# A change to a kernel

A Trainium2 kernel in Tile for eight cores. Each change is traced through the code before it is run; then its result is given, and at the end why.

## The inputs

From the reference program:

~~~python
D_MODEL = 1024
BATCH = 1
SEQ = 128
DEPTH = 1
DEC_BATCH = 1
DEC_SEQ = 1024
PAST_LEN = 128
GRID_W = 64
N_FOURIER_GROUPS = 4
FOURIER_GROUP = D_MODEL // 8
D_FOURIER = N_FOURIER_GROUPS * FOURIER_GROUP
N_HEADS = 8
QK_NOPE = D_MODEL // 16
QK_ROPE = D_MODEL // 32
V_DIM = D_MODEL // 16
Q_RANK = D_MODEL // 4
KV_RANK = D_MODEL // 8
D_ATTN = N_HEADS * V_DIM
ROPE_THETA = 10000.0
EPS = 1e-6
Q_BLOCK = 128
SPLITS = (D_FOURIER, D_FOURIER, Q_RANK, KV_RANK, QK_ROPE, D_ATTN, D_MODEL, D_MODEL)
D_IN = 2 * D_FOURIER + Q_RANK + KV_RANK + QK_ROPE + D_ATTN + 2 * D_MODEL
kernel_name = 'fnet_mla_gated_hybrid_dit_step'
_drawn_inputs = setup_float32
def setup_float32(seed: int = 0) -> dict:
    key = jax.random.key(0)
    ks = jax.random.split(key, 20)
    f32 = jnp.float32
    def nrm(k, shape, scale=1.0):
        return jax.random.normal(k, shape, dtype=f32) * scale
    return {
        'x_prompt': nrm(ks[0], (BATCH, SEQ, D_MODEL)),
        'x_sample': nrm(ks[1], (DEC_BATCH, DEC_SEQ, D_MODEL)),
        'cache_ckv': nrm(ks[2], (DEC_BATCH, DEPTH, PAST_LEN, KV_RANK)),
        'cache_krope': nrm(ks[3], (DEC_BATCH, DEPTH, PAST_LEN, QK_ROPE)),
        'c': nrm(ks[4], (DEC_BATCH, D_MODEL)),
        'c_ctx': nrm(ks[5], (D_MODEL,)),
        'w_ada': nrm(ks[6], (DEPTH, D_MODEL, 3 * D_MODEL), 0.5 * D_MODEL ** -0.5),
        'b_ada': nrm(ks[7], (DEPTH, 3 * D_MODEL), 0.02),
        'w_in': nrm(ks[8], (DEPTH, D_MODEL, D_IN), D_MODEL ** -0.5),
        'q_norm_g': 1.0 + nrm(ks[9], (DEPTH, Q_RANK), 0.02),
        'w_uq': nrm(ks[10], (DEPTH, Q_RANK, N_HEADS * (QK_NOPE + QK_ROPE)), Q_RANK ** -0.5),
        'kv_norm_g': 1.0 + nrm(ks[11], (DEPTH, KV_RANK), 0.02),
        'w_ukv': nrm(ks[12], (DEPTH, KV_RANK, N_HEADS * (QK_NOPE + V_DIM)), KV_RANK ** -0.5),
        'w_f_out': nrm(ks[13], (DEPTH, D_FOURIER, D_MODEL), D_FOURIER ** -0.5),
        'w_a_out': nrm(ks[14], (DEPTH, D_ATTN, D_MODEL), D_ATTN ** -0.5),
        'w_out': nrm(ks[15], (DEPTH, D_MODEL, D_MODEL), D_MODEL ** -0.5),
        'final_norm_g': 1.0 + nrm(ks[16], (D_MODEL,), 0.02),
    }
def setup_float32(seed=0):
    import zlib
    import numpy as np
    out = dict(_drawn_inputs(seed))
    spreads = {}
    factors = {'cache_ckv': 8.0,
     'cache_krope': 8.0,
     'q_norm_g': 8.0,
     'w_uq': 3.951,
     'final_norm_g': 2.857}
    for name, (base, spread) in spreads.items():
        noise = np.random.default_rng([zlib.crc32(name.encode()), seed]).standard_normal(out[name].shape)
        drawn = base * np.exp(spread * noise) if base else spread * noise
        out[name] = __import__('jax').numpy.asarray(drawn.astype(out[name].dtype))
    for name, factor in factors.items():
        out[name] = (out[name] * factor).astype(out[name].dtype)
    return out
def setup_inputs():
    return {k: jnp.asarray(v).astype(jnp.bfloat16) for k, v in setup_float32(0).items()}
~~~

## The kernel

This version passes the check below. Parts that the changes do not touch are left out, as marked.

~~~python
import numpy as np
import concourse.bass as bass
import concourse.tile as tile
from concourse import mybir
from concourse.libnrt import PhysicalAddress
from concourse.kernels.custom_comms.operand import get_peer_info
ALLC = ("core_a", "core_b", "hbm")
G = [list(range(8))]
F32 = mybir.dt.float32
F16 = mybir.dt.float16
BF = mybir.dt.bfloat16
AF = mybir.ActivationFunctionType
ALU = mybir.AluOpType
EPS = 1e-6
QSCALE = 96.0 ** -0.5
def input_shard_spec():
    return {
        "x_prompt": (None, ALLC, None),
        "x_sample": (None, ALLC, None),
        "w_ada": (None, None, ALLC),
        "b_ada": (None, ALLC),
        "w_ukv": (None, None, ("core_a", "core_b")),
    }
def _tables():
    f16 = np.float16
    ident = np.eye(128)
# ... lines 27 to 53 left out
    pr = np.zeros((2, 128, 2, 64), f16)
# ... lines 55 to 74 left out
def _chip(arm):
    base = arm.logical - arm.logical % 8
    cores = [PhysicalAddress(arm.pa.node_id, arm.pa.rid, pnc) for pnc in range(8)]
    return arm.logical % 8, {q.to_logical() - base: q for q in cores}
def kernel(tc, ins, outs):
# ... lines 80 to 84 left out
    V, A, P, T = nc.vector, nc.scalar, nc.gpsimd, nc.tensor
    from contextlib import ExitStack
    with ExitStack() as st:
        sb = st.enter_context(tc.sbuf_pool(name="sb", bufs=1))
# ... lines 89 to 92 left out
        po = st.enter_context(tc.psum_pool(name="po", bufs=1))
        st.enter_context(tc.manual_schedule())
        def mm(dt=F32, n=512):
            return pmm.tile([128, n], dt, name="mm", tag="mm")
        def m2(dt=F32, n=512):
            return psm.tile([128, n], dt, name="m2", tag="ps")
        def pi(ap):
            return ap.rearrange("q (p i) -> q p i", p=2)
        def ip(ap):
            return ap.rearrange("q (i p) -> q p i", p=2)
        modA = sb.tile([128, 8, 6], F32, name="modA")
        ckvA = sb.tile([128, 8, 144], F16, name="ckvA")
        K = [sb.tile([128, 8, 144], F16, name=f"K{a}") for a in range(2)]
        Kc = [sb.tile([128, 128], F16, name=f"Kc{a}") for a in range(2)]
        Qs = sb.tile([128, 2, 8, 64], F16, name="Qs")
        Qp = sb.tile([128, 2, 8, 8], F16, name="Qp")
        uR = sb.tile([128, 8, 144], BF, name="uR")
        XR = sb.tile([128, 8, 144], BF, name="XR")
        H = sb.tile([128, 2, 8, 160], F16, name="H")
        Mr = sb.tile([128, 8, 144], BF, name="Mr")
        yA = [sb.tile([128, 8, 256], BF, name=f"yA{h}") for h in range(4)]
        yP = sb.tile([128, 8, 65], F32, name="yP")
        xpA = sb.tile([16, 8, 128], BF, name="xpA")
        mgpA = sb.tile([128, 8, 8, 16], BF, name="mgpA")
        hT = H[:, 0]
        cc = st.enter_context(tc.collective(replica_groups=G, shared_outs=[xpA[:], modA[:], ckvA[:], K[0][0:96], K[1][0:96], Qs[0:96], Qp[0:96], uR[:], XR[:], H[:, 1], Mr[:], mgpA[:], *[t[:] for t in yA], yP[:]], sems=19))
        S = list(cc.sems)
        def gather(out, in_, pat, a2a=False):
            s = S.pop(0)
            inc = cc.remote_dma_broadcast_einops(out, in_, remote_sem=s, **({"rearrange": pat} if a2a else {"repeat": pat}))
            cc.wait_inc(s, inc, acquire=[out])
        def to_peer(out, in_):
            s = S.pop(0)
            for arm in tc.SwitchCoreId([mybir.EngineType.Pool], n=128):
                r, chip = _chip(arm)
                i = get_peer_info(arm.pa, chip[r ^ 1])
                cc.remote_dma(out, in_, remote_sem=s, pid=i.peer_pid, routing_id=i.peer_routing_id, dma_engine_mask=i.peer_dma_mask)
                cc.wait_inc(s, bin(i.peer_dma_mask).count("1"), acquire=[out])
        def to_root(first, pairs):
            ss_ = [S.pop(0) for _ in range(1 + len(pairs))]
            for arm in tc.SwitchCoreId([mybir.EngineType.Pool], n=128):
                r, chip = _chip(arm)
                i = get_peer_info(arm.pa, chip[0])
                mask = {n: bin(get_peer_info(q, chip[0]).peer_dma_mask).count("1") for n, q in chip.items()}
                for k, (s, (out, in_)) in enumerate(zip(ss_, [first] + pairs)):
                    if r or k == 0:
                        cc.remote_dma(out[:, r, :], in_, remote_sem=s, pid=i.peer_pid, routing_id=i.peer_routing_id, dma_engine_mask=i.peer_dma_mask)
                    if r == 0:
                        cc.wait_inc(s, sum(c for n, c in mask.items() if n or k == 0), acquire=[out])
        hist = []
        def sync_dep(a, b):
            tc.add_manual_dep(a.ins, b.ins.name, mybir.DependencyInfo(mybir.DependencyClass.Sync, mybir.DependencyReason.DATA), reason="pace")
        def load(out, in_, lag=2, after=None):
            d = nc.sync.dma_start(out=out, in_=in_)
            if lag and len(hist) >= lag:
                sync_dep(d, hist[-lag])
            if after is not None:
                sync_dep(d, after)
            hist.append(d)
        winv = ins["w_in"][0].rearrange("(k p) n -> p k n", p=128)
        def wtile(name, n, tag=None):
            return sb.tile([128, 8, n], BF, name=name, tag=tag or name)
        xt = sb.tile([128, 1024], BF, name="xt")
        xp = sb.tile([128, 128], BF, name="xp")
        cs = sb.tile([128, 2, 8], BF, name="cs")
        wada = sb.tile([128, 8, 384], BF, name="wada", tag="wada")
        bada = sb.tile([128, 3], BF, name="bada")
        cst = sb.tile([128, 512], F16, name="cst")
# ... lines 161 to 170 left out
        ident, dftc = cst[:, 0:128], cst[:, 256:512]
        wlr = wtile("wlr", 416)
        load(wlr[:, 0:4, :], winv[:, 0:4, 1024:1440], 0)
        pid = nc.sync.partition_id()
        par = nc.sync.snap(pid % 2)
        onc = sb.tile([128, 2, 128], BF, name="onc")
        wrm = sb.tile([128, 512], BF, name="wrm")
        epsT = sb.tile([128, 1], F32, name="epsT")
        ss = sb.tile([128, 2], F32, name="ss")
        nm = sb.tile([128, 138], F16, name="nm")
        nmv = nm[:, 0:10].rearrange("p (a c) -> p a c", a=2)
        Vt = sb.tile([128, 10, 2, 65], BF, name="Vt")
        V.memset(wrm[:], 1.0)
        V.memset(epsT[:], EPS)
        blk = sb.tile([128, 128], F32, name="blk")
        P.memset(blk[:], 1.0)
        for base, a, b in ((0, -8, 1), (7, 8, -1)):
            P.affine_select(blk[:].rearrange("p (g i) -> p g i", i=8), blk[:].rearrange("p (g i) -> p g i", i=8), pattern=[[a, 16], [0, 8]], compare_op=ALU.is_ge, fill=0.0, base=base, channel_multiplier=b)
        P.memset(H[:, 0, :, 144:160], 0.0)
        P.memset(yP[:], 0.0)
        kr0 = sb.tile([128, 144], F16, name="kr0", tag="kr0")
        onp = sb.tile([128, 2, 64], F16, name="onp")
        c16 = sb.tile([128, 256], F16, name="c16")
        P.memset(kr0[0:96], 0.0)
        P.memset(onp[0:64], 0.0)
        P.memset(c16[:, 160:256], 0.0)
        def warm(n):
            pw_ = po.tile([128, 512], F32, name="pwarm", tag="pr")
            for _ in range(n):
                T.matmul(pw_[:], wrm[:, 0:128], wrm[:], start=True, stop=True)
        warm(8)
        ex = sb.tile([128, 2, 8], F32, name="ex")
        A.activation(ex[:], cs[:], AF.Exp, scale=-1.0)
        V.tensor_scalar(ex[:], ex[:], 1.0, None, ALU.add)
        V.reciprocal(ex[:], ex[:])
        sc16 = sb.tile([128, 8, 2], F16, name="sc16")
        V.tensor_tensor(sc16[:].rearrange("p k c -> p c k"), ex[:], cs[:], ALU.mult)
        V.memset(onc[:, 0], 1.0 / 128)
        V.memset(onc[:, 1], 1.0 / 256)
# ... lines 210 to 212 left out
        def rows(t, v):
            ap = t[96:97] if v else t[96:128]
            if len(ap.shape) > 2:
                ap = ap.rearrange("p r c -> p (r c)") if len(ap.shape) == 3 else ap.rearrange("p a r c -> p (a r c)")
            P.memset(ap.bitcast(F32), one2 if v else 0.0)
# ... lines 218 to 221 left out
        junk = sb.tile([128, 1024], BF, name="junk")
        rs = sb.tile([128, 2], F32, name="rs")
        A.activation(junk[:, 0:128], xp[:], AF.Square, accum_out=ss[:, 1:2])
        A.activation(junk[:], xt[:], AF.Square, accum_out=ss[:, 0:1])
        rsa = A.activation(rs[:, 0:1], ss[:, 0:1], AF.Ln, scale=1.0 / 1024, bias=epsT[:])
        A.activation(rs[:, 0:1], rs[:, 0:1], AF.Exp, scale=-0.5)
        xhp = sb.tile([128, 128], F16, name="xhp")
        pss = pst.tile([128, 512], F32, name="pss", tag="s2")
        T.matmul(pss[:, 0:1], blk[:], ss[:, 1:2], start=True, stop=True)
        A.activation(rs[:, 1:2], pss[:, 0:1], AF.Ln, scale=1.0 / 1024, bias=epsT[:])
        A.activation(rs[:, 1:2], rs[:, 1:2], AF.Exp, scale=-0.5)
        pa = mm()
        for kh in range(2):
# ... lines 235 to 239 left out
        mods = sb.tile([128, 3, 2], F32, name="mods")
        madd = V.tensor_tensor(mods[:], pa[:, 0:6].rearrange("p (i c) -> p i c", c=2), bada[:].unsqueeze(2).broadcast_to([128, 3, 2]), ALU.add)
        gather(modA[:], mods[:].rearrange("p i c -> p (i c)"), "R p f -> S p R f")
        xh = sb.tile([128, 1024], F16, name="xh", tag="xh")
        for h in range(2):
            V.tensor_scalar(xh[:, 512 * h:512 * h + 512], xt[:, 512 * h:512 * h + 512], rs[:, 0:1], None, ALU.mult)
        rs_t = sb.tile([128, 153], F32, name="rs_t")
        load(wlr[:, 4:8, :], winv[:, 4:8, 1024:1440], 0, rsa)
        load(rs_t[:], rs_d[bass.ds(pid, 1)].rearrange("a p c -> (a p) c"), 0)
        rope, sg, sel = rs_t[:, 0:144], rs_t[:, 144:145], rs_t[:, 145:153]
        kg = sb.tile([128, 3], BF, name="kg")
        nc.sync.dma_start(out=kg[:, 0:1], in_=ins["kv_norm_g"][0].rearrange("(k p) -> p k", p=128))
        nc.sync.dma_start(out=kg[:, 1:3], in_=ins["q_norm_g"][0].rearrange("(k p) -> p k", p=128))
        wu = wtile("wu", 512)
        def load_w(t, c0, lag=2, step=None, after=None, hs=(0, 1)):
            for h in hs:
                if step is None:
                    src = winv[:, :, c0 + 256 * h:c0 + 256 * h + 256]
                else:
                    src = winv[:, :, bass.ds(nc.sync.snap(par * step + c0 + 256 * h), 256)]
                load(t[:, :, 256 * h:256 * h + 256], src, lag, after)
        load_w(wu, 0, 0, None, None, (0,))
        wuq = sb.tile([128, 2, 8, 96], BF, name="wuq", tag="wuq")
# ... lines 263 to 265 left out
        tab = sb.tile([128, 2432], F16, name="tab")
# ... lines 267 to 270 left out
        wfa = sb.tile([128, 4, 1024], BF, name="wfa")
        def load_fa(name):
            nc.sync.dma_start(out=wfa[:], in_=ins[name][0].rearrange("(k p) n -> p k n", p=128))
        gB = sb.tile([128, 1024], BF, name="gB", tag="wada")
        wop = sb.tile([128, 8, 128], BF, name="wop", tag="wlr")
        xps = sb.tile([16, 8, 128], BF, name="xps", tag="wuq")
        xpc = sb.tile([128, 128], BF, name="xpc")
        gPo = sb.tile([128, 128], BF, name="gPo")
        wo = sb.tile([128, 8, 1024], BF, name="wo")
        wov = ins["w_out"][0].rearrange("(k p) n -> p k n", p=128)
        pts = []
        for h in range(2):
# ... lines 283 to 285 left out
            for k in range(4):
                d0 = (2 * k + h) * 128
                T.transpose(pv[:, k, :], xh[:, d0:d0 + 128], ident)
        ptp = pst.tile([128, 1024], F16, name="ptp", tag="s2")
        V.tensor_scalar(xhp[:], xp[:], rs[:, 1:2], None, ALU.mult)
        T.transpose(ptp[:, 0:128], xhp[:], ident)
        warm(4)
        mv = modA[:].rearrange("p r (i c) -> p (r i) c", c=2)
        sc1 = sb.tile([128, 8, 2], F32, name="sc1")
        V.tensor_scalar(sc1[:], mv[:, 8:16, :], 1.0, None, ALU.add)
        tpm = sb.tile([128, 8, 16], F32, name="tpm", tag="tpm")
        V.tensor_tensor(tpm[:], ptp[:, 0:128].rearrange("q (t k) -> q k t", k=8), sc1[:, :, 1:2].broadcast_to([128, 8, 16]), ALU.mult)
        V.tensor_tensor(hT[:, :, 128:144].rearrange("q k (p i) -> q k p i", p=2), tpm[:].rearrange("q k (i p) -> q k p i", p=2),
                        mv[:, 0:8, 1:2].unsqueeze(3).broadcast_to([128, 8, 2, 8]), ALU.add)
        for kk in range(8):
            pv = pts[kk % 2][:, kk // 2]
            if kk % 2 == 0:
                hv = V.tensor_scalar(pi(hT[:, kk, 0:128]), ip(pv), sc1[:, kk, 0:1], mv[:, kk, 0:1], ALU.mult, ALU.add)
            else:
                A.activation(pi(hT[:, kk, 0:128]), ip(pv), AF.Identity, scale=sc1[:, kk, 0:1], bias=mv[:, kk, 0:1])
        gBc = sb.tile([128, 8, 128], F16, name="gBc", tag="gBc")
        gRow = sb.tile([128, 1024], F16, name="gRow", tag="xh")
        def g_bc(h):
            P.tensor_scalar(gBc[:, 4 * h:4 * h + 4], mv[:, 16 + 4 * h:20 + 4 * h, 0:1].broadcast_to([128, 4, 128]), 0.5, None, ALU.mult)
        g_bc(0)
        load_w(wz, 512, 0, 928, hv, (0,))
        cch = sb.tile([128, 160], BF, name="cch")
        nc.sync.dma_start(out=cch[:, 0:128], in_=ins["cache_ckv"][0, 0])
        nc.sync.dma_start(out=cch[:, 128:160], in_=ins["cache_krope"][0, 0])
        wukv = sb.tile([128, 2, 128], BF, name="wukv")
        nc.sync.dma_start(out=wukv[:], in_=ins["w_ukv"][0].rearrange("p (a e) -> p a e", a=2))
        nc.sync.dma_start(out=cst[:, 256:512], in_=cst_d[:, 256:512])
        to_peer(H[:, 1], H[:, 0])
        g_bc(1)
        wr = sb.tile([128, 2, 8, 128], BF, name="wr")
        for (d, s) in ((104, 64), (120, 80)):
            P.tensor_copy(wr[:, :, :, d:d + 8], wuq[:, :, :, s:s + 8])
        kgf = sb.tile([128, 3], F32, name="kgf")
        wkv = sb.tile([128, 2, 2, 64], BF, name="wkv")
        wk_ap = wkv[:, 0].rearrange("c a e -> c (a e)")
        wv_ap = wkv[:, 1].rearrange("c a e -> c (a e)")
        cT = sb.tile([128, 128], F16, name="cT")
        pl = m2()
        pk = m2()
        KO = (1, 0, 3, 2, 5, 4, 7, 6)
        for k in KO:
# ... lines 332 to 335 left out
        sq = sb.tile([128, 432], BF, name="sq")
        A.activation(sq[:, 144:432], pl[:, 144:432], AF.Square)
        A.activation(sq[:, 0:144], pl[:, 0:144], AF.Square)
        krs = sb.tile([32, 144], F16, name="krs")
        kt1 = sb.tile([32, 144], F32, name="kt1")
        kt2 = sb.tile([32, 144], F32, name="kt2")
        V.tensor_copy(kr0[96:128], pk[96:128, 0:144])
        V.tensor_copy(kgf[:], kg[:])
        V.tensor_tensor(kt1[:], pk[96:128, 0:144], rope[0:32, :], ALU.mult)
        uS = sb.tile([128, 4, 2, 144], BF, name="uS")
        def u_part(h, pu=None, ts=(0, 1)):
            pu = mm() if pu is None else pu
            for t in ts:
                g = 2 * h + t
                for k in range(8):
                    T.matmul(pu[:, t * 144:(t + 1) * 144], wu[:, k, g * 128:(g + 1) * 128], hT[:, k, 0:144], start=(k == 0), stop=(k == 7))
            return pu
        def u_evac(h, pu):
            A.copy(uS[:, 2 * h:2 * h + 2, 0, :], pu[:, 0:288].rearrange("p (a c) -> p a c", a=2))
        def u_dup(h):
            P.tensor_copy(uS[:, 2 * h:2 * h + 2, 1, :], uS[:, 2 * h:2 * h + 2, 0, :])
        pn = pst.tile([128, 512], F32, name="pn", tag="s2")
        pn2 = m2()
        pr_ = pst.tile([128, 512], F32, name="pr_", tag="s2")
        T.matmul(pn[:, 144:288], onc[:, 1], sq[:, 144:288], start=True, stop=False)
        T.matmul(pn[:, 144:288], onc[:, 1], sq[:, 288:432], start=False, stop=True)
        T.matmul(pn2[:, 0:144], onc[:, 0], sq[:, 0:144], start=True, stop=True)
        pu0 = u_part(0)
        T.matmul(pr_[:, 0:144], cst[:, 128:256], kr0[:], start=True, stop=True)
        pgr = []
        def g_row(h):
            pgr.append(m2())
            for k in range(4):
                T.matmul(pgr[h][:, k * 128:(k + 1) * 128], gBc[:, 4 * h + k, :], ident, start=True, stop=True)
        g_row(0)
        rl = sb.tile([128, 288], F32, name="rl", tag="rl")
        A.activation(rl[:, 144:288], pn[:, 144:288], AF.Ln, bias=epsT[:])
        A.activation(rl[:, 144:288], rl[:, 144:288], AF.Exp, scale=-0.5)
        A.activation(rl[:, 0:144], pn2[:, 0:144], AF.Ln, bias=epsT[:])
        A.activation(rl[:, 0:144], rl[:, 0:144], AF.Exp, scale=-0.5)
        for (d, s) in ((96, 72), (112, 88)):
            A.activation(wr[:, :, :, d:d + 8], wuq[:, :, :, s:s + 8], AF.Copy, scale=-1.0)
        u_evac(0, pu0)
        A.preload_act_table_set("exp_and_others")
        ckvn = sb.tile([128, 144], F16, name="ckvn")
        cqn = sb.tile([128, 2, 144], F16, name="cqn")
        for t in range(2):
            V.scalar_tensor_tensor(cqn[:, t, :], pl[:, 144 * (t + 1):144 * (t + 2)], kgf[:, t + 1:t + 2], rl[:, 144:288], ALU.mult, ALU.mult)
        for h in range(2):
            V.tensor_copy(wr[:, :, 4 * h:4 * h + 4, 0:96], wuq[:, :, 4 * h:4 * h + 4, :])
        kvn = V.scalar_tensor_tensor(ckvn[:], pl[:, 0:144], kgf[:, 0:1], rl[:, 0:144], ALU.mult, ALU.mult)
        V.tensor_tensor(kt2[:], pr_[0:32, 0:144], rope[32:64, :], ALU.mult)
        krl = V.tensor_tensor(krs[:], kt1[:], kt2[:], ALU.add)
        gather(ckvA[:], ckvn[:], "R q c -> S q R c")
        gather(K[0][64:96], krs[:], "R q c -> S q R c")
# ... lines 391 to 393 left out
        qs = sb.tile([96, 8, 2, 64], F16, name="qs")
        qsp = sb.tile([96, 8, 2, 8], F16, name="qsp")
        def sp(ap):
            return ap[:, :, 0:128].rearrange("q a (p i) -> q a p i", p=2)
        def prm(ap):
            return ap[:, :, 128:144].rearrange("q a (p i) -> q a p i", p=2)
        pqs = []
        for j in range(4):
            pq = mm() if j == 0 else (pst.tile([128, 512], F32, name="pq", tag="s2") if j < 3 else m2())
# ... lines 403 to 407 left out
        qts = [sb.tile([128, 2, 144], F16, name=f"qt{j}") for j in range(4)]
        qt2 = [sb.tile([96, 2, 144], F16, name=f"qu{j}") for j in range(4)]
        def q_mult(j):
            V.tensor_tensor(qts[j][64:128], pqs[j][64:128], rope[64:128, :].unsqueeze(1).broadcast_to([64, 2, 144]), ALU.mult)
        qlast = [None]
        def q_rest(j):
            qo = qs[:, 2 * j:2 * j + 2].rearrange("q p a i -> q a p i")
            qpo = qsp[:, 2 * j:2 * j + 2].rearrange("q p a i -> q a p i")
            (A.copy, P.tensor_copy, A.copy, V.tensor_copy)[j](qt2[j][64:96], qts[j][96:128])
            A.activation(qo[0:64], sp(pqs[j][0:64]), AF.Copy, scale=QSCALE)
            A.activation(qpo[0:64], prm(pqs[j][0:64]), AF.Copy, scale=QSCALE)
            qlast[:] = [V.tensor_tensor(qo[64:96], sp(qts[j][64:96]), sp(qt2[j][64:96]), ALU.add)]
            P.tensor_tensor(qpo[64:96], prm(qts[j][64:96]), prm(qt2[j][64:96]), ALU.add)
        q_mult(0)
        for j in range(4):
# ... lines 423 to 434 left out
            load_fa("w_f_out")
        with cmp.Else():
            load_fa("w_a_out")
        for h in range(4):
            load(wo[:, 2 * h:2 * h + 2, :], wov[:, 2 * h:2 * h + 2, :])
        load(wop[:], ins["w_out"][0].rearrange("(k p) (r n) -> r p k n", p=128, r=8)[bass.ds(pid, 1)].rearrange("a p k n -> (a p) k n"))
        load(gPo[:], ins["final_norm_g"].rearrange("(r n) -> r n", r=8)[bass.ds(pid, 1)].broadcast_to([128, 128]))
        load(gB[:], ins["final_norm_g"][:].unsqueeze(0).broadcast_to([128, 1024]))
        gather(Qs[0:96], qs[:], "R q S a i -> S q a R i", a2a=True)
        gather(Qp[0:96], qsp[:], "R q S a i -> S q a R i", a2a=True)
        gPc = sb.tile([128, 8], F32, name="gPc")
        gps = sb.tile([128, 1], F32, name="gps")
        sz = sb.tile([128, 4, 2, 144], BF, name="sz")
        tg = sb.tile([128, 8, 2, 144], F16, name="tg")
        hx = [H[:, :, k, 0:144] for k in range(8)]
        def fillers():
            for g in range(4):
                pz = mm()
                for k in range(8):
                    if k == 4:
                        yield
                    T.matmul(pz[:, 0:288], wz[:, k, g * 128:(g + 1) * 128], hx[k], start=(k == 0), stop=(k == 7))
                tz = wk.tile([128, 288], F32, name="tz")
                A.activation(tz[:], pz[:, 0:288], AF.Tanh, scale=0.5)
                zc = wk.tile([128, 288], BF, name="zc")
                A.copy(zc[:], pz[:, 0:288])
                P.tensor_scalar(tz[:], tz[:], 1.0, None, ALU.add)
                P.tensor_tensor(sz[:, g].rearrange("p o c -> p (o c)"), tz[:], zc[:], ALU.mult)
                yield
            for g in range(8):
                pg = mm()
                for k in range(8):
                    if k == 4:
                        yield
                    T.matmul(pg[:, 0:288], wg[g // 4][:, k, (g % 4) * 128:(g % 4 + 1) * 128], hx[k], start=(k == 0), stop=(k == 7))
                A.activation(tg[:, g].rearrange("p o c -> p (o c)"), pg[:, 0:288], AF.Tanh, scale=0.5)
                yield
        fl = fillers()
        def half(n=1):
            for _ in range(n):
                next(fl, None)
        def fill(n=1):
            half(2 * n)
        ckf = ckvA[:].rearrange("c r i -> c (r i)")
        def k_mm(n):
            pkk = m2() if n else pst.tile([128, 512], F32, name="pkk", tag="s2")
            T.matmul(pkk[:, 0:384], wk_ap, ckf[:, n * 384:(n + 1) * 384], start=True, stop=True)
            return pkk
        def k_ev(n, pkk):
            for a in range(2):
                dst, src = K[a][0:64].rearrange("c r i -> c (r i)")[:, n * 384:(n + 1) * 384], pkk[64 * a:64 * a + 64, 0:384]
                (A.copy if n == 1 else V.tensor_copy)(dst, src)
        fill(1)
        A.copy(gRow[:, 0:512], pgr[0][:])
        A.copy(gRow[:, 512:1024], pgr[1][:])
        half(1)
        pc = po.tile([128, 256], F16, name="pc", tag="pr")
        T.transpose(pc[:, 0:128], c16[:, 0:128], ident)
        T.transpose(pc[:, 128:256], c16[:, 128:256], ident)
        V.tensor_copy(cT[:], pc[:, 0:128])
        V.tensor_copy(wkv[:].rearrange("c t a e -> c a t e"), wukv[:].rearrange("c a (t e) -> c a t e", t=2))
        cp = sb.tile([128, 8, 8, 2], F16, name="cp")
# ... lines 497 to 501 left out
        pkc = pst.tile([128, 512], F32, name="pkc", tag="s2")
# ... lines 503 to 505 left out
        for a in range(2):
            A.copy(Kc[a][64:96, :], pc[0:32, 128:256])
        k_ev(2, k_mm(2))
        fill(1)
        kp = [sb.tile([128, 8, 8, 2], F16, name=f"kp{a}") for a in range(2)]
# ... lines 511 to 513 left out
        for n in range(0, 10, 4):
            pvv = pst.tile([128, 512], F32, name="pvv", tag="s2") if n < 8 else po.tile([128, 512], F32, name="pvv", tag="pr")
            m = min(4, 10 - n)
            for t in range(m):
                T.matmul(pvv[:, t * 128:(t + 1) * 128], vs[n + t], wv_ap, start=True, stop=True)
            A.copy(Vt[:, n:n + m, :, 0:64], pvv[:, 0:m * 128].rearrange("p (t a e) -> p t a e", t=m, a=2))
        Xs = sb.tile([128, 8, 144], BF, name="Xs")
        Xv = Xs[:].rearrange("c (i b) (o t) -> c i b o t", b=2, o=2)
        on = sb.tile([128, 4, 2, 64], F16, name="on")
        QA = [Qs[:, a].rearrange("q r i -> q (r i)") for a in range(2)]
        QP = [Qp[:, a].rearrange("q r i -> q (r i)") for a in range(2)]
        mxs = sb.tile([128, 2, 4, 3], F32, name="mxs")
        KP = [kp[a][:].rearrange("c r i p -> c (r i p)") for a in range(2)]
        UN = [(a, f) for a in range(2) for f in range(2)]
        AX = mybir.AxisListType.X
        def max_step(u, s):
            a, f = UN[u]
            ps = m2()
            if s == 0:
                for t in range(2):
                    q0 = (2 * f + t) * 128
                    T.matmul(ps[:, t * 128:(t + 1) * 128], QA[a][:, q0:q0 + 128], Kc[a][:], start=True, stop=True)
                if f == 0:
                    T.matmul(ps[:, 256:384], Qp[:].rearrange("q a r i -> q (a r i)"), KP[a], start=True, stop=True)
                V.tensor_reduce(mxs[:, a, 2 * f:2 * f + 2, 2:3], ps[:, 0:256].rearrange("p (t k) -> p t k", t=2), AX, ALU.max)
                if f == 0:
                    V.tensor_reduce(nmv[64 * a:64 * a + 64, a, 4:5], ps[64 * a:64 * a + 64, 256:384], AX, ALU.max, negate=True)
            else:
                t, n = 2 * f + (s - 1) // 2, (s - 1) % 2
                T.matmul(ps[:], QA[a][:, t * 128:(t + 1) * 128], K[a][:, 4 * n:4 * n + 4, 0:128], start=True, stop=True)
                V.tensor_reduce(mxs[:, a, t, n:n + 1], ps[:], AX, ALU.max)
                if s == 4:
                    V.tensor_reduce(nmv[:, a, 2 * f:2 * f + 2], mxs[:, a, 2 * f:2 * f + 2, :], AX, ALU.max, negate=True)
        def row(u):
            a, f = UN[u]
            prow = m2(F16, 384) if u == 3 else mm(F16, 384)
            for t in range(2):
                T.transpose(prow[:, t * 128:(t + 1) * 128], nm[:, 5 * a + 2 * f + t:5 * a + 2 * f + t + 128], ident)
            if f == 0:
                T.transpose(prow[:, 256:384], nm[:, 5 * a + 4:5 * a + 132], ident)
            A.copy(QA[a][96:97, 256 * f:256 * f + 256], prow[0:1, 0:256])
            if f == 0:
                A.copy(QP[a][96:97], prow[0:1, 256 + 64 * a:320 + 64 * a])
        pov = [None, None]
        pes = {}
        def s_step(u, s):
            a, f = UN[u]
            if f == 0 and s == 0:
                pov[a] = po.tile([128, 5, 65], F32, name="pov", tag="pr")
            pe = wk.tile([128, 512], BF, name="pe", bufs=4)
            s2 = pst.tile([128, 512], F32, name="s2", tag="s2")
# ... lines 565 to 569 left out
            else:
                n = 256 if f else 320
                T.matmul(s2[:, 0:256], Kc[a][:], q, start=True, stop=True)
                if f == 0:
                    T.matmul(s2[:, 256:320], KP[a], QP[a], start=True, stop=True)
            A.activation(pe[:, 0:n], s2[:, 0:n], AF.Exp)
            pes[u, s] = pe
        def p_v(u, s):
            a, f = UN[u]
            pe = pes.pop((u, s))
            for j in range(2 if s < 4 else 1):
                kt = 2 * s + j
                for t in range(2):
                    T.matmul(pov[a][:, 2 * f + t, :], pe[:, 256 * j + t * 128:256 * j + (t + 1) * 128], Vt[:, kt, a, :], start=(u % 2 == 0 and kt == 0 and t == 0), stop=(kt == 8), skip_group_check=True)
            if s == 4 and f == 0:
                T.matmul(pov[a][:, 4, :], pe[:, 192:320], Vt[:, 9, a, :], start=False, stop=True, skip_group_check=True)
        def norm_o(a):
            rc = wk.tile([128, 5], F32, name="rc")
            p_ = pov[a]
            V.reciprocal(rc[:, 0:4].unsqueeze(2), p_[:, 0:4, 64:65])
            V.reciprocal(rc[64:128, 4:5], p_[64:128, 4, 64:65])
            V.scalar_tensor_tensor(on[:, :, a, :], p_[:, 0:4, 0:64], 0.5, rc[:, 0:4].unsqueeze(2).broadcast_to([128, 4, 64]), ALU.mult, ALU.mult)
            V.tensor_scalar(onp[64:128, a, :], p_[64:128, 4, 0:64], rc[64:128, 4:5], 0.5, ALU.mult, ALU.mult)
        uc = sb.tile([128, 4, 128], F16, name="uc", tag="rl")
        up = sb.tile([128, 8, 8, 2], F16, name="up")
        ucn = sb.tile([128, 2, 128], F16, name="ucn")
        ud = sb.tile([128, 5, 256], F16, name="ud")
        def dft_c(n, m):
            pd = mm()
            for t in range(m):
                o, (e, r) = pd[:, t * 256:(t + 1) * 256], divmod(n + t, 2)
                if e == 2:
                    T.matmul(o, up[:].rearrange("c r i p -> c (r i p)"), dftc, start=True, stop=True)
                else:
                    T.matmul(o, uc[:, r], dftc, start=True, stop=False)
                    T.matmul(o, ucn[:, r] if e else uc[:, 2 + r], dftq, start=False, stop=True)
            V.tensor_copy(ud[:, n:n + m, :], pd[:, 0:m * 256].rearrange("p (t f) -> p t f", t=m))
        wog = sb.tile([128, 8, 1024], BF, name="wog")
        def w_gate(k):
            (P if k in (2, 4, 6) else V).tensor_tensor(wog[:, k, :], wo[:, k, :], gRow[:], ALU.mult)
        scl = 0.5 / float(np.sqrt(1024 * 128.0))
        pfs = []
        def pf_part(cs2):
            if cs2 == 0:
                pfs.append(m2())
            for e in range(2):
                for r in range(2):
                    T.matmul(pfs[0][:, 256 * e:256 * e + 256], ud[:, 2 * e + r, cs2 * 128:(cs2 + 1) * 128], seq[:, cs2, r, e, :], start=(cs2 == 0 and r == 0 and e == 0), stop=(cs2 == 1 and r == 1), skip_group_check=True)
        def pf_out():
            for e in range(2):
                A.activation(Xv[:, :, 0, :, 0:64].rearrange("c i o (t e) -> e c i o t", e=2)[e], pfs[0][:, 256 * e:256 * e + 256].rearrange("c (i o t) -> c i o t", i=4, o=2), AF.Copy, scale=scl)
            pfp = m2()
            for cs2 in range(2):
                T.matmul(pfp[:, 0:64], ud[:, 4, cs2 * 128:(cs2 + 1) * 128], prt[:, cs2, :], start=(cs2 == 0), stop=(cs2 == 1))
            A.activation(Xv[:, :, 0, :, 64:72], pfp[:, 0:64].rearrange("c (i o t) -> c i o t", i=4, o=2), AF.Copy, scale=0.5 / 128.0)
        steps = [(u, s) for u in range(4) for s in range(5)]
        msteps = [(0, s) for s in (1, 2, 0, 3, 4)] + steps[5:]
        LAG, PV = 8, 2
        for i in range(21 + LAG + PV):
# ... lines 629 to 639 left out
                pu1 = u_part(1, None, (0,))
            if i == 4:
                u_evac(1, u_part(1, pu1, (1,)))
                u_dup(1)
            if i == 4:
                gather(uR[:], uS[:].rearrange("c g p i -> c (g p) i"), "R c S i -> S c R i", a2a=True)
                gather(xpA[:], xps[:], "R t S c -> S t R c", a2a=True)
                for r in range(8):
                    load(xpc[16 * r:16 * r + 16, :], xpA[:, r, :], 0)
            if i == 6:
                P.tensor_tensor(gPc[:], mv[:, 16:24, 1], sel, ALU.mult)
                P.tensor_scalar(gPc[:], gPc[:], 0.5, None, ALU.mult)
            if i in (0, 1, 6, 8, 20, 21, 23, 26, 28, 29):
                half()
            if i == 12:
                P.tensor_scalar(uc[:], uR[:, 4:8, 0:128], sg[:, 0:1], None, ALU.mult)
                P.tensor_tensor(uc[:], uc[:], uR[:, 0:4, 0:128], ALU.add)
                P.tensor_scalar(ucn[:], uc[:, 2:4], -1.0, None, ALU.mult)
                P.tensor_copy(up[:], uR[:, :, 128:144].rearrange("c r (p i) -> c r i p", p=2))
            if i == 22:
                V.tensor_reduce(gps[:], gPc[:], AX, ALU.add)
            if 20 < i < 29:
                w_gate(i - 21)
            if i in (12, 17):
                row((i - 7) // 5)
            if 0 <= i - LAG < 20:
                s_step(*steps[i - LAG])
            j = i - LAG - PV - (i > 18)
            if i != 19 and 0 <= j < 20:
                p_v(*steps[j])
                if j == 9:
                    norm_o(0)
        norm_o(1)
        fill(1)
        pA = m2(F16, 640)
        for t in range(4):
            T.transpose(pA[:, t * 128:(t + 1) * 128], on[:, t].rearrange("q a e -> q (a e)"), ident)
        T.transpose(pA[:, 512:640], onp[:].rearrange("q a e -> q (a e)"), ident)
        pAs = pA[:, 0:512].rearrange("c (i o t) -> c i o t", i=4, o=2)
        pAp = pA[:, 576:640].rearrange("c (i o t) -> c i o t", i=4, o=2)
        for o in range(2):
            V.tensor_copy(Xv[:, :, 1, o, 0:64], pAs[:, :, 1 - o, :])
            V.tensor_copy(Xv[:, :, 1, o, 64:72], pAp[:, :, 1 - o, :])
        gather(XR[:], Xs[:], "R c S i -> S c R i", a2a=True)
        fill(100)
        A.preload_act_table_set("natural_log_exp_and_others")
        Xm = sb.tile([128, 4, 2, 144], BF, name="Xm")
        M = sb.tile([128, 2, 8, 144], BF, name="M")
        mg = sb.tile([128, 8, 128], BF, name="mg")
        mgp = sb.tile([128, 8, 16], BF, name="mgp")
        def mg_add(k):
            V.tensor_tensor(mg[:, k:k + 2].rearrange("c k (i p) -> c k p i", p=2), M[:, 0, k:k + 2, 0:128].rearrange("c k (p i) -> c k p i", p=2),
                            Mr[:, k:k + 2, 0:128].rearrange("c k (p i) -> c k p i", p=2), ALU.add)
        def mgp_add(k):
            P.tensor_tensor(mgp[:, k:k + 4], M[:, 0, k:k + 4, 128:144], Mr[:, k:k + 4, 128:144], ALU.add)
        for o in range(2):
            for c0, n, t0 in ((0, 64, 0), (128, 8, 64)):
                V.tensor_tensor(Xm[:, :, o, c0:c0 + 2 * n].rearrange("c g (p i) -> c g p i", p=2),
                                XR[:, :, o * 72 + t0:o * 72 + t0 + n].rearrange("c (g p) i -> c g p i", p=2),
                                sz[:, :, o, c0:c0 + 2 * n].rearrange("c g (p i) -> c g p i", p=2), ALU.mult)
        for n in range(8):
            py = mm() if n % 2 else pst.tile([128, 512], F32, name="py", tag="s2")
            for k in range(4):
                T.matmul(py[:, 0:288], wfa[:, k, n * 128:(n + 1) * 128], Xm[:, k].rearrange("c o t -> c (o t)"), start=(k == 0), stop=(k == 3))
            V.scalar_tensor_tensor(M[:, :, n, :], tg[:, n], 1.0, py[:, 0:288].rearrange("p (o c) -> p o c", o=2), ALU.add, ALU.mult)
            if n % 4 == 3:
                to_peer(Mr[:, n - 3:n + 1], M[:, 1, n - 3:n + 1])
            if n == 6:
                mg_add(0)
        pws = [m2(), m2(), m2()]
        PW = [pws[0][:], pws[1][:, 0:256], pws[2][:, 0:256]]
        WC = ((0, 512), (512, 768), (768, 1024))
        for h in range(3):
            T.matmul(PW[h], ident, xt[:, WC[h][0]:WC[h][1]], start=True, stop=False)
        mgp_add(0)
        mg_add(2)
        mgp_add(4)
        mg_add(4)
        mg_add(6)
        gather(mgpA[:].rearrange("q r k t -> q r (k t)"), mgp[:].rearrange("q k t -> q (k t)"), "R q c -> S q R c")
        s3 = sb.tile([128, 4], F32, name="s3")
        r3 = sb.tile([128, 4], F32, name="r3")
        pp = po.tile([128, 8, 16], F32, name="pp", tag="pr")
        def w_main(kh, h, k0=None, k1=None):
            for k in range(4 * kh if k0 is None else k0, 4 * kh + 4 if k1 is None else k1):
                T.matmul(PW[h], mg[:, k, :], wog[:, k, WC[h][0]:WC[h][1]], start=False, stop=(k == 7))
        ppx = pst.tile([128, 512], F32, name="ppx", tag="s2")
        oT = sb.tile([128, 128], F16, name="oT", tag="kr0")
        zp = sb.tile([128, 65], F32, name="zp", tag="tpm")
        yt = sb.tile([128, 1024], BF, name="yt", tag="gBc")
        ys = [yt[:, 256 * h:256 * h + 256] for h in range(4)]
        for h in range(3):
            w_main(0, h)
        T.matmul(ppx[:, 0:128], ident, xpc[:], start=True, stop=False)
        w_main(1, 0)
        for k in range(8):
            T.matmul(pp[:], wop[:, k, :], mgpA[:, :, k, :], start=(k == 0), stop=(k == 7))
        V.tensor_scalar(oT[:].rearrange("q (r i p) -> q r p i", r=8, p=2), pp[:].rearrange("q r (p i) -> q r p i", p=2), gps[:], None, ALU.mult)
        w_main(1, 1)
        T.matmul(ppx[:, 0:128], oT[:], ident, start=False, stop=True)
        w_main(1, 2)
        A.activation(junk[:, 0:512], PW[0], AF.Square, accum_out=s3[:, 0:1])
        A.activation(junk[:, 768:1024], PW[1], AF.Square, accum_out=s3[:, 2:3])
        V.tensor_scalar(r3[:, 0:1], s3[:, 0:1], 1.0 / 1024, EPS, ALU.mult, ALU.add)
        V.tensor_tensor(zp[:, 0:64].bitcast(BF), ppx[:, 0:128], gPo[:], ALU.mult)
        V.scalar_tensor_tensor(r3[:, 0:1], s3[:, 2:3], 1.0 / 1024, r3[:, 0:1], ALU.mult, ALU.add)
        A.activation(junk[:, 512:640], ppx[:, 0:128], AF.Square, accum_out=zp[:, 64:65])
        A.activation(junk[:, 640:896], PW[2], AF.Square, accum_out=s3[:, 1:2])
        A.activation(r3[:, 1:2], s3[:, 1:2], AF.Ln, scale=1.0 / 1024, bias=r3[:, 0:1])
        A.activation(r3[:, 1:2], r3[:, 1:2], AF.Exp, scale=-0.5)
        pso = mm(F16, 256)
        T.transpose(pso[:, 0:128], cp[:].rearrange("c r i p -> c (r i p)"), ident)
        T.transpose(pso[:, 128:160], kp[0][64:96].rearrange("c r i p -> c (r i p)"), ident[64:96, 64:96])
        sto = sb.tile([128, 160], BF, name="sto")
        V.tensor_copy(sto[:], pso[:, 0:160])
        nc.sync.dma_start(out=outs[2][0, 0], in_=sto[:, 0:128])
        nc.sync.dma_start(out=outs[3][0, 0], in_=sto[:, 128:160])
        for h in range(4):
            src = PW[0][:, 256 * h:256 * h + 256] if h < 2 else PW[h - 1]
            V.scalar_tensor_tensor(ys[h], src, r3[:, 1:2], gB[:, 256 * h:256 * h + 256], ALU.mult, ALU.mult)
        to_root((yP[:], zp[:]), [(yA[0][64 * e:64 * e + 64], ys[0][64 * e:64 * e + 64]) for e in range(2)] + [(yA[h][:], ys[h]) for h in range(1, 4)])
        A.activation(junk[:, 0:8], yP[:, :, 64:65].rearrange("t r o -> t (r o)"), AF.Copy, accum_out=r3[:, 2:3])
        A.activation(r3[:, 3:4], r3[:, 2:3], AF.Ln, scale=1.0 / 1024, bias=epsT[:])
        A.activation(r3[:, 3:4], r3[:, 3:4], AF.Exp, scale=-0.5)
        jv, yv = junk[:].rearrange("t (r d) -> t r d", r=8), yP[:, :, 0:64].bitcast(BF)
        V.tensor_scalar(jv[:, 3:8], yv[:, 3:8], r3[:, 3:4], None, ALU.mult)
        A.activation(jv[:, 0:3], yv[:, 0:3], AF.Copy, scale=r3[:, 3:4])
        o1 = outs[1][0].rearrange("(r t) d -> t r d", r=8)
        with tc.If(pid == 0):
            for h in range(2):
                nc.sync.dma_start(out=o1[:, 0, 512 * h:512 * h + 512], in_=yt[:, 512 * h:512 * h + 512])
            nc.sync.dma_start(out=outs[0][0], in_=junk[:])
            for e in range(2):
                nc.sync.dma_start(out=o1[64 * e:64 * e + 64, 1:8, 0:256], in_=yA[0][64 * e:64 * e + 64, 1:8, :])
            for h in range(1, 4):
                nc.sync.dma_start(out=o1[:, 1:8, 256 * h:256 * h + 256], in_=yA[h][:, 1:8, :])
~~~

## The check

Each version is built for the chip and then run in the instruction-level simulator with its race detector on. The run must end, and the outputs must be finite and agree with the reference within bounds. A version can fail by a data race, a semaphore race, a deadlock, NaN or inf, wrong values, a read of memory that it has not written, or a refusal by the build. The simulator fills memory that was never written with NaN and refuses most reads of bytes that still belong to an earlier tile. Tile gives a tile its slot at its first write; tiles of one tag take their slots in the order in which the code first writes them, while other ready work may be reordered; a deadlock over slots is found when the kernel is built. The race detector takes semaphore waits and drains, with what follows from them, as order. Queue order serves between TensorE's matmuls and transposes, except in the row-tile case below; on another engine it does not order a compute instruction's write after an earlier compute instruction's read, whatever the distance. It also counts as data races, when nothing orders them, two engines on one PSUM bank and 32-partition quadrant, reads included; two matmuls from different row tiles of one tiling mode into one bank and quadrant; and two Pool instructions in which different Q7 cores both read or both write the same 16 partitions, the cores being counted from each operand's start partition. A wait on an engine's compute instruction covers its earlier compute instructions. Most reads of SBUF or PSUM bytes last written under another tensor's name are refused, padding included.

## Change 1, to the kernel above

~~~diff
--- before.py
+++ after.py
@@ -444,6 +444,8 @@
         gather(Qp[0:96], qsp[:], "R q S a i -> S q a R i", a2a=True)
         gPc = sb.tile([128, 8], F32, name="gPc")
         gps = sb.tile([128, 1], F32, name="gps")
+        gPb = sb.tile([128, 128], F16, name="gPb")
+        gPr = sb.tile([128, 128], F16, name="gPr")
         sz = sb.tile([128, 4, 2, 144], BF, name="sz")
         tg = sb.tile([128, 8, 2, 144], F16, name="tg")
         hx = [H[:, :, k, 0:144] for k in range(8)]
@@ -649,6 +651,8 @@
             if i == 6:
                 P.tensor_tensor(gPc[:], mv[:, 16:24, 1], sel, ALU.mult)
                 P.tensor_scalar(gPc[:], gPc[:], 0.5, None, ALU.mult)
+            if i == 11:
+                V.tensor_reduce(gps[:], gPc[:], AX, ALU.add)
             if i in (0, 1, 6, 8, 20, 21, 23, 26, 28, 29):
                 half()
             if i == 12:
@@ -656,8 +660,12 @@
                 P.tensor_tensor(uc[:], uc[:], uR[:, 0:4, 0:128], ALU.add)
                 P.tensor_scalar(ucn[:], uc[:, 2:4], -1.0, None, ALU.mult)
                 P.tensor_copy(up[:], uR[:, :, 128:144].rearrange("c r (p i) -> c r i p", p=2))
-            if i == 22:
-                V.tensor_reduce(gps[:], gPc[:], AX, ALU.add)
+            if i == 12:
+                P.tensor_copy(gPb[:], gps[:].broadcast_to([128, 128]))
+            if i == 25:
+                pgp = m2()
+                T.matmul(pgp[:, 0:128], gPb[:], ident, start=True, stop=True)
+                A.copy(gPr[:], pgp[:, 0:128])
             if 20 < i < 29:
                 w_gate(i - 21)
             if i in (12, 17):
@@ -681,6 +689,7 @@
             V.tensor_copy(Xv[:, :, 1, o, 0:64], pAs[:, :, 1 - o, :])
             V.tensor_copy(Xv[:, :, 1, o, 64:72], pAp[:, :, 1 - o, :])
         gather(XR[:], Xs[:], "R c S i -> S c R i", a2a=True)
+        P.tensor_tensor(wop[:], wop[:], gPr[:].unsqueeze(1).broadcast_to([128, 8, 128]), ALU.mult)
         fill(100)
         A.preload_act_table_set("natural_log_exp_and_others")
         Xm = sb.tile([128, 4, 2, 144], BF, name="Xm")
@@ -691,7 +700,8 @@
             V.tensor_tensor(mg[:, k:k + 2].rearrange("c k (i p) -> c k p i", p=2), M[:, 0, k:k + 2, 0:128].rearrange("c k (p i) -> c k p i", p=2),
                             Mr[:, k:k + 2, 0:128].rearrange("c k (p i) -> c k p i", p=2), ALU.add)
         def mgp_add(k):
-            P.tensor_tensor(mgp[:, k:k + 4], M[:, 0, k:k + 4, 128:144], Mr[:, k:k + 4, 128:144], ALU.add)
+            P.tensor_tensor(mgp[:, k:k + 4].rearrange("c k (i p) -> c k p i", p=2), M[:, 0, k:k + 4, 128:144].rearrange("c k (p i) -> c k p i", p=2),
+                            Mr[:, k:k + 4, 128:144].rearrange("c k (p i) -> c k p i", p=2), ALU.add)
         for o in range(2):
             for c0, n, t0 in ((0, 64, 0), (128, 8, 64)):
                 V.tensor_tensor(Xm[:, :, o, c0:c0 + 2 * n].rearrange("c g (p i) -> c g p i", p=2),
@@ -719,31 +729,30 @@
         gather(mgpA[:].rearrange("q r k t -> q r (k t)"), mgp[:].rearrange("q k t -> q (k t)"), "R q c -> S q R c")
         s3 = sb.tile([128, 4], F32, name="s3")
         r3 = sb.tile([128, 4], F32, name="r3")
-        pp = po.tile([128, 8, 16], F32, name="pp", tag="pr")
         def w_main(kh, h, k0=None, k1=None):
             for k in range(4 * kh if k0 is None else k0, 4 * kh + 4 if k1 is None else k1):
                 T.matmul(PW[h], mg[:, k, :], wog[:, k, WC[h][0]:WC[h][1]], start=False, stop=(k == 7))
         ppx = pst.tile([128, 512], F32, name="ppx", tag="s2")
-        oT = sb.tile([128, 128], F16, name="oT", tag="kr0")
         zp = sb.tile([128, 65], F32, name="zp", tag="tpm")
         yt = sb.tile([128, 1024], BF, name="yt", tag="gBc")
         ys = [yt[:, 256 * h:256 * h + 256] for h in range(4)]
         for h in range(3):
             w_main(0, h)
+        mgpC = sb.tile([128, 8, 128], BF, name="mgpC")
+        for h in range(2):
+            V.tensor_copy(mgpC[:, 4 * h:4 * h + 4].rearrange("q k (r t) -> q k r t", r=8), mgpA[:, :, 4 * h:4 * h + 4, :].rearrange("q r k t -> q k r t"))
         T.matmul(ppx[:, 0:128], ident, xpc[:], start=True, stop=False)
         w_main(1, 0)
+        w_main(1, 1)
         for k in range(8):
-            T.matmul(pp[:], wop[:, k, :], mgpA[:, :, k, :], start=(k == 0), stop=(k == 7))
-        V.tensor_scalar(oT[:].rearrange("q (r i p) -> q r p i", r=8, p=2), pp[:].rearrange("q r (p i) -> q r p i", p=2), gps[:], None, ALU.mult)
-        w_main(1, 1)
-        T.matmul(ppx[:, 0:128], oT[:], ident, start=False, stop=True)
+            T.matmul(ppx[:, 0:128], mgpC[:, k, :], wop[:, k, :], start=False, stop=(k == 7))
         w_main(1, 2)
+        V.tensor_tensor(zp[:, 0:64].bitcast(BF), ppx[:, 0:128], gPo[:], ALU.mult)
         A.activation(junk[:, 0:512], PW[0], AF.Square, accum_out=s3[:, 0:1])
+        A.activation(junk[:, 512:640], ppx[:, 0:128], AF.Square, accum_out=zp[:, 64:65])
         A.activation(junk[:, 768:1024], PW[1], AF.Square, accum_out=s3[:, 2:3])
         V.tensor_scalar(r3[:, 0:1], s3[:, 0:1], 1.0 / 1024, EPS, ALU.mult, ALU.add)
-        V.tensor_tensor(zp[:, 0:64].bitcast(BF), ppx[:, 0:128], gPo[:], ALU.mult)
         V.scalar_tensor_tensor(r3[:, 0:1], s3[:, 2:3], 1.0 / 1024, r3[:, 0:1], ALU.mult, ALU.add)
-        A.activation(junk[:, 512:640], ppx[:, 0:128], AF.Square, accum_out=zp[:, 64:65])
         A.activation(junk[:, 640:896], PW[2], AF.Square, accum_out=s3[:, 1:2])
         A.activation(r3[:, 1:2], s3[:, 1:2], AF.Ln, scale=1.0 / 1024, bias=r3[:, 0:1])
         A.activation(r3[:, 1:2], r3[:, 1:2], AF.Exp, scale=-0.5)
@@ -754,21 +763,23 @@
         V.tensor_copy(sto[:], pso[:, 0:160])
         nc.sync.dma_start(out=outs[2][0, 0], in_=sto[:, 0:128])
         nc.sync.dma_start(out=outs[3][0, 0], in_=sto[:, 128:160])
-        for h in range(4):
+        def ys_out(h):
             src = PW[0][:, 256 * h:256 * h + 256] if h < 2 else PW[h - 1]
             V.scalar_tensor_tensor(ys[h], src, r3[:, 1:2], gB[:, 256 * h:256 * h + 256], ALU.mult, ALU.mult)
+        for h in range(4):
+            ys_out(h)
+        r4 = sb.tile([128, 2], F32, name="r4")
         to_root((yP[:], zp[:]), [(yA[0][64 * e:64 * e + 64], ys[0][64 * e:64 * e + 64]) for e in range(2)] + [(yA[h][:], ys[h]) for h in range(1, 4)])
-        A.activation(junk[:, 0:8], yP[:, :, 64:65].rearrange("t r o -> t (r o)"), AF.Copy, accum_out=r3[:, 2:3])
-        A.activation(r3[:, 3:4], r3[:, 2:3], AF.Ln, scale=1.0 / 1024, bias=epsT[:])
-        A.activation(r3[:, 3:4], r3[:, 3:4], AF.Exp, scale=-0.5)
+        A.activation(junk[:, 0:8], yP[:, :, 64:65].rearrange("t r o -> t (r o)"), AF.Copy, accum_out=r4[:, 0:1])
+        A.activation(r4[:, 1:2], r4[:, 0:1], AF.Ln, scale=1.0 / 1024, bias=epsT[:])
+        A.activation(r4[:, 1:2], r4[:, 1:2], AF.Exp, scale=-0.5)
         jv, yv = junk[:].rearrange("t (r d) -> t r d", r=8), yP[:, :, 0:64].bitcast(BF)
-        V.tensor_scalar(jv[:, 3:8], yv[:, 3:8], r3[:, 3:4], None, ALU.mult)
-        A.activation(jv[:, 0:3], yv[:, 0:3], AF.Copy, scale=r3[:, 3:4])
+        A.activation(jv[:], yv[:], AF.Copy, scale=r4[:, 1:2])
         o1 = outs[1][0].rearrange("(r t) d -> t r d", r=8)
         with tc.If(pid == 0):
-            for h in range(2):
-                nc.sync.dma_start(out=o1[:, 0, 512 * h:512 * h + 512], in_=yt[:, 512 * h:512 * h + 512])
+            nc.sync.dma_start(out=o1[:, 0, 0:512], in_=yt[:, 0:512])
             nc.sync.dma_start(out=outs[0][0], in_=junk[:])
+            nc.sync.dma_start(out=o1[:, 0, 512:1024], in_=yt[:, 512:1024])
             for e in range(2):
                 nc.sync.dma_start(out=o1[64 * e:64 * e + 64, 1:8, 0:256], in_=yA[0][64 * e:64 * e + 64, 1:8, :])
             for h in range(1, 4):
~~~

### Trace

1. The diff, in order.
   - New SBUF tiles `gPb` and `gPr`, [128,128] F16.
   - The reduce into `gps` moves on VectorE from i==22 to i==11.
   - At i==12 Pool copies `gps`, broadcast, into `gPb`.
   - At i==25 a matmul goes from `gPb` and `ident` into a new `m2()` tile (tag "ps"), and ScalarE copies it to `gPr`.
   - After the XR gather, Pool multiplies `wop` by `gPr` in place.
   - `mgp_add` permutes its 16 columns.
   - `pp` (tag "pr") and `oT` (tag "kr0") go; `mgpC` [128,8,128] BF comes, filled by VectorE from `mgpA`.
   - The `ppx` group takes eight matmuls from `mgpC` and `wop`; `w_main(1, 1)` moves ahead of them.
   - The `zp` product and the Square over `ppx` move earlier.
   - `ys_out` wraps the old loop; `r4` replaces `r3[:, 2:4]`.
   - The `jv` scaling becomes one ScalarE instruction over all eight blocks.
   - The DMA of the second half of `yt` follows that of `junk`.

2. Is the gate right as a row? `gPb[q, j] = gps[q]`. A matmul gives lhsT.T @ rhs, so `pgp[j, n]` is the sum over q of `gPb[q, j]` times `ident[q, n]`, which is `gps[n]`. Every partition of `gPr` therefore holds the gate of output column n. Formerly `pp[n, token]` was scaled by `gps[n]` with n on partitions, then transposed. Scaling `wop[q, k, n]` by `gPr[q, n]` is the same product. The extra rounding is one bf16 rounding of `wop`, as `wog` takes already in `w_gate`. The values agree.

3. Is `gps` ready at i==11? `gPc` is written twice on Pool at i==6, then reduced into `gps` at i==11 on VectorE, and `gps` is then read on Pool at i==12. Each reader comes later in the code than its writer, and Tile tracks these accesses. VectorE may wait for Pool's gather at i==4, but that gather needs only what the peers send up to their own i==4, so no cycle appears. No later line writes `gPc` or `gps`, so the earlier reduce sees the final values.

4. Token order. `M[..., 128:144]` holds columns in (p i) order, position 8p+i. Formerly `mgp` kept it and `oT` was written at column 16r+2i+p. Now `mgp_add` writes view "(i p) -> p i": for p=1, i=3 it reads column 11 and writes column 7, which is 2·3+1. The last, p=1, i=7, goes from 15 to 15. The p=0, i=0 case is 0 to 0. `Mr` is read under the same view as `M`, so the sum pairs equal positions. Both calls (k=0 and k=4) fill all of `mgp`. The pattern has three free dimensions, as the Pool add of `qpo` has, and all operands start at partition 0, so each Q7 core keeps its own partitions.

5. `mgpC`: for h=0, k 0 to 3, destination [128,4,8,16] and source `mgpA[:, :, 0:4, :]` turned to the same shape; h=1 does k 4 to 7. Column 16r+t of block k is `mgpA[q, r, k, t]`, hence token 16r+t. The 1024 elements per partition are all written before PE reads them. Does VectorE now need the gather's arrival, which PE waited for before? `gather` names `acquire=[out]` on `mgpA`, so a following reader of any engine depends on it, just as VectorE reads `XR` after its gather. The gather itself is issued earlier and needs only `mgp`, so VectorE blocking there holds up nothing the gather wants.

6. The `ppx` group. `T.matmul(ppx[:, 0:128], ident, xpc[:], start=True, stop=False)` is followed by eight with start=False, the last with stop at k=7. Output is [token, n]; `xpc` rows are loaded at 16r to 16r+15, the same token order. Between them come `w_main(1, 0)` and `w_main(1, 1)`, which write `PW[0]` and `PW[1]`, other tiles and so other banks. The Trainium skill's PSUM page says `first_mm` clears only its own bank in the quadrants written, so no partial sum is lost. The operands are BF against BF in SBUF, legal for TensorE.

7. Can the `m2()` at i==25 deadlock over slots? `pws = [m2(), m2(), m2()]` stays live together, so the tag has at least three slots. `pgp` is written once and read by the next ScalarE line, then freed. Of the long-lived tiles in the printed code only `pfs[0]` can be open there; `max_step` and `row` tiles are read within their own step. One or two slots remain. Where `pf_part` is called is left out; whichever call surrounds i==25, one held tile leaves room. `pfp` is first written after ScalarE has read `pfs[0]`. The later tiles keep their relative order. No cycle is formed.

8. `wop` in place on Pool. The writer is the DMA `load(wop[:], ...)`, issued before the loop on the sync queue; the Pool multiply reads under the same name, so its wait is a tracked one. Element k,q,n is read and written at the same address. `gPr` is full, all 128 columns, since i==25. PE reads `wop` only at the end. SBUF operands only: legal for Pool. `gPb` and `gPr` read by PE and Pool are likewise SBUF; `pgp` is read by ScalarE, not Pool.

9. Bank conflict on `ppx`? VectorE reads it for `zp`, then ScalarE for Square. Two engines reading one bank would count, but the tracker in Tile orders a same-bank pair of two engines, and the accesses were a pair before in the same order. The intervening Square reads `PW[0]`, a separate bank. `zp` columns 0 to 63 come from VectorE and 64 from ScalarE: disjoint, and all 65 written before `to_root`.

10. `junk`: Squares write 0:512, 512:640, 768:1024, then 640:896. The last two overlap and are now adjacent on ScalarE; both are throwaway writes, tracked as write after write, and ScalarE is FIFO. The accumulator columns `s3` 0, 2, 1 each precede their reader. `jv` then covers all of `junk` after those; the DMA to `outs[0]` reads after it.

11. `r4`: column 0 is the accumulator output, column 1 the Ln result, then Exp in place, then the scale. Each is written before it is read; dropping `r3[:, 2:4]` leaves no reader. `yv` [128,8,128] matches `jv`. On cores other than 0, `yP` is zero from its memset, so Ln sees EPS and stays finite. The two `yt` DMAs cover columns 0:1024 once.

12. Removed tiles: `oT` no longer takes the "kr0" slot and `pp` no longer takes "pr"; no line still names either. SBUF grows by about 2.5 KiB per partition (256 + 256 + 2048 + 8), and some tiles are left out, so no total is formed. Semaphores: no gather is added, so the 19 stand.

13. Forecast: nothing found fails. The riskiest new access is VectorE's read of `mgpA`, closed by `cc.wait_inc(s, inc, acquire=[out])`. The remaining doubt is the left-out lines around the "ps" slots.

Verdict before the run: it passes the check (chance of passing: 88 in 100).

### Result

The version passed the check.

## Why change 1 passed

A near version read memory that it had not written, or went out of bounds:

~~~text
concourse.bass_interp.WorkerFailure: Worker process crashed during simulation: 2 (exit code 1), 3 (exit code 1), 4 (exit code 1), 5 (exit code 1), 6 (exit code 1), 7 (exit code 1), 8 (exit code 1)
Worker 2 raised RuntimeError: Attempt to read data for sbuf tensor yt_1916 (id: 146) accessed memory that's potentially conflicting with
- gBc_301 (line 306, id: 66)
(The other workers' errors are in this exception's `raised`, and on stderr.)
~~~

From that version to this one:

~~~diff
--- before.py
+++ after.py
@@ -767,14 +767,13 @@
             src = PW[0][:, 256 * h:256 * h + 256] if h < 2 else PW[h - 1]
             V.scalar_tensor_tensor(ys[h], src, r3[:, 1:2], gB[:, 256 * h:256 * h + 256], ALU.mult, ALU.mult)
-        ys_out(0)
+        for h in range(4):
+            ys_out(h)
         r4 = sb.tile([128, 2], F32, name="r4")
         to_root((yP[:], zp[:]), [(yA[0][64 * e:64 * e + 64], ys[0][64 * e:64 * e + 64]) for e in range(2)] + [(yA[h][:], ys[h]) for h in range(1, 4)])
-        V.tensor_reduce(r4[:, 0:1], yP[:, :, 64:65].rearrange("t r o -> t (r o)"), AX, ALU.add)
+        A.activation(junk[:, 0:8], yP[:, :, 64:65].rearrange("t r o -> t (r o)"), AF.Copy, accum_out=r4[:, 0:1])
         A.activation(r4[:, 1:2], r4[:, 0:1], AF.Ln, scale=1.0 / 1024, bias=epsT[:])
         A.activation(r4[:, 1:2], r4[:, 1:2], AF.Exp, scale=-0.5)
         jv, yv = junk[:].rearrange("t (r d) -> t r d", r=8), yP[:, :, 0:64].bitcast(BF)
         A.activation(jv[:], yv[:], AF.Copy, scale=r4[:, 1:2])
-        for h in range(1, 4):
-            ys_out(h)
         o1 = outs[1][0].rearrange("(r t) d -> t r d", r=8)
         with tc.If(pid == 0):
~~~

The place where it could most easily have broken is the split of the final loop into `ys_out(h)`. `yt` takes the slot tagged "gBc", and `ys[h]` is 256 of its 1024 columns. `to_root` sends all four quarters: `ys[0]` in two halves, then `(yA[h][:], ys[h])` for h 1 to 3. In the passing version `for h in range(4):` with `ys_out(h)` stands before `to_root`, so columns 0:1024 are written under the name `yt` before any send reads them. The old kernel's loop stood there too.

The near version called only `ys_out(0)` before `to_root` and the other three after it. Columns 256:1024 then still held `gBc`'s bytes, and the run refused a read "for sbuf tensor yt_1916" against "gBc_301". The message names both tensors. The only other readers of `yt` are the output DMAs under `tc.If(pid == 0)`, which follow all four writes, so the reader is a send of one of `ys[1]` to `ys[3]`. The crashed workers, 2 to 8, fit `if r or k == 0`: core 0 sends only `zp`.

The deciding rule is the check's: most reads of bytes last written under another tensor's name are refused, and the read for this send was one. The one other difference, the engine of the `yP` sum, does not explain this message.

The trace in hindsight. The forecast was right, but no step tested the real risk. Step 1 says "`ys_out` wraps the old loop" and no later step asks whether all four quarters of `yt` precede `to_root`; step 11 checks only the two output DMAs. Step 13 ranks the `mgpA` read as riskiest.

Step 2 is false in "The extra rounding is one bf16 rounding of `wop`": `gps` is F32 and is also rounded to F16 in `gPb`. Step 6 is false in "The operands are BF against BF" for the group's opener, which multiplies `ident`, F16, by `xpc`, BF.

Step 7 rested on left-out lines for the callers of `pf_part`; the pass settles its slot doubt, and the refusal and value doubts, for the simulator. The chip is not run.

To carry over. When a loop that fills a tile in parts becomes a function that can be called later, check that each part sent to another core is written, under that tile's name, before the send in code order, above all where the tile shares a tag with an earlier one.
